# A change to a kernel

A Trainium2 kernel in raw Bass. Each change is traced through the code before it is run; then its result is given, and at the end why.

## The inputs

From the reference program:

~~~python
D_MODEL = 2048
BATCH = 1
SEQ = 256
DEPTH = 1
CHUNK = 64
Q_BLOCK = 128
SB_HEADS = 8
SB_HEAD_DIM = 128
D_SB = SB_HEADS * SB_HEAD_DIM
D_CONV = D_MODEL // 2
CONV_WIDTH = 31
D_FF = 4 * D_MODEL
EPS = 1e-6
IN_SPLITS = (D_SB, D_SB, D_SB, D_CONV, D_CONV, D_MODEL, D_MODEL)
D_IN = sum(IN_SPLITS)
MEM_LEN = 256
RMS_EPS = 1e-6
DN_HEAD_DIM = 128
DN_WIDTH = D_MODEL // 2
DN_HEADS = DN_WIDTH // DN_HEAD_DIM
DN_CONV = 4
DN_CHUNK = 64
RW_HEAD_DIM = 64
RW_WIDTH = D_MODEL - DN_WIDTH
RW_HEADS = RW_WIDTH // RW_HEAD_DIM
RW_DECAY_LORA = 64
RW_AAA_LORA = 64
RW_GATE_LORA = 128
RW_GN_EPS = 64e-5
DN_COLS = 4 * DN_WIDTH + 2 * DN_HEADS
RW_COLS = 3 * RW_WIDTH + RW_DECAY_LORA + RW_AAA_LORA + RW_GATE_LORA
IN_COLS = DN_COLS + RW_COLS
XA_HEADS = 4
XA_HEAD_DIM = 128
XA_WIDTH = XA_HEADS * XA_HEAD_DIM
FFN_HIDDEN = 4 * D_MODEL
_drawn_inputs = setup_inputs
def setup_inputs(seed=0):
    out = dict(first_inputs(seed))
    for name, value in second_inputs(seed + 1).items():
        if name != "x":
            out[name + "_2"] = value
    return out
def setup_inputs(seed=0):
    import zlib
    import numpy as np
    out = dict(_drawn_inputs(seed))
    spreads = {}
    factors = {'g_conv_ln': 3.865,
     'b_conv_ln': 4.654,
     'g_post_mix': 3.362,
     'g_pre_mlp': 3.772,
     'g_post_mlp': 4.06,
     'mix_norm_w_2': 4.854,
     'dn_norm_w_2': 64.0,
     'rw_w2_2': 64.0,
     'rw_a0_2': 5.393,
     'rw_a2_2': 5.964,
     'rw_k_k_2': 64.0,
     'rw_k_a_2': 8.0,
     'rw_ln_w_2': 175.908,
     'rw_ln_b_2': 200.0,
     'xa_norm_w_2': 42.911,
     'mem_norm_w_2': 43.053,
     'ffn_norm_w_2': 35.328,
     'final_norm_w_2': 21.082}
    for name, (base, spread) in spreads.items():
        noise = np.random.default_rng([zlib.crc32(name.encode()), seed]).standard_normal(out[name].shape)
        drawn = base * np.exp(spread * noise) if base else spread * noise
        out[name] = jnp.asarray(drawn.astype(out[name].dtype))
    for name, factor in factors.items():
        out[name] = (out[name] * factor).astype(out[name].dtype)
    return out
~~~

## The kernel

This version passes the check below. Parts that the changes do not touch are left out, as marked.

~~~python
from contextlib import ExitStack
import numpy as np
import concourse.bass as bass
from concourse import mybir
F32 = mybir.dt.float32
F32R = mybir.dt.float32r
ALU = mybir.AluOpType
ACT = mybir.ActivationFunctionType
AX = mybir.AxisListType
P = 128
T = 256
D = 2048
DT = D // P
EPS = 1e-6
PAD = 4
COLS = T + PAD
BW = 256
KG = 4
RING = 4
# ... lines 20 to 24 left out
FF_PIECES = 4
# ... lines 26 to 38 left out
CONSTS = ["ident", "ones", "upto", "before", "before_big", "incl", "ones_head"]
# ... lines 40 to 47 left out
    before = (i[:, None] < i[None, :]).astype(np.float32)
# ... lines 49 to 62 left out
class Gemm:
    def __init__(self, plan, name, w, k, n0, n, x, kind, dst, x_from=0, bias=None, k0=0, apart=P, norm=None):
        self.name, self.w, self.n0, self.x, self.kind, self.dst = name, w, n0, x, kind, dst
        self.k0, self.x_from, self.bias, self.apart, self.norm = k0, x_from, bias, apart, norm
        self.tokens = kind in ("tokens", "tokens add")
        self.kg, self.bw = (KG // 2, 2 * BW) if self.tokens else (KG, BW)
        self.groups = k // (P * self.kg)
        self.blocks = n // self.bw
        self.b0, self.s0, self.sum0, self.sq0 = plan.blocks, plan.slabs, plan.sums, plan.squares
        self.h0 = plan.halves
        plan.halves += 0 if self.tokens else self.blocks
        self.unroll = 4 if self.groups == 1 else 2
        self.turn = self.unroll * self.groups
        plan.blocks += self.blocks
        plan.slabs += self.blocks * self.groups
        plan.sums += self.blocks if kind != "store" and not self.tokens else 0
        plan.squares += self.blocks if kind == "relu2" else 0
        plan.stages.append(self)
        assert self.s0 % RING == 0 and self.turn % RING == 0
    def slab(self, i, block, j):
        o = block * self.groups + j
        return o % RING, self.s0 // RING + i * (self.turn // RING) + o // RING, self.s0 + i * self.turn + o
class Steps:
    def __init__(self, sem, names):
        self.sem, self.names, self.n = sem, names, 0
    def at(self, name, r=0):
        return r * len(self.names) + self.names.index(name) + 1
    def done(self, ins, name, r=0):
# ... lines 91 to 93 left out
    def wait(self, eng, name, r=0):
        eng.wait_ge(self.sem, self.at(name, r))
class Plan:
    def __init__(self):
        self.blocks = self.slabs = self.sums = self.squares = self.halves = 0
        self.stages = []
def build_program(nc, a, out):
    plan = Plan()
    ctx = ExitStack()
    with ctx:
# ... lines 104 to 111 left out
        def sem(name):
            return ctx.enter_context(nc.semaphore(name))
        raw = at("raw", [P, RING, KG, BW], F32)
        hi = at("hi", [P, RING, KG, BW], F32R)
        lo = at("lo", [P, RING, KG, BW], F32R)
        half = at("half", [P, 2, T], F32)
        sq = at("sq", [P, 2, T], F32)
        rs = at("rs", [P, T], F32)
        sq_sum = at("sq_sum", [P, T], F32)
        resid = at("resid", [P, DT, T], F32)
        xa_at = top[0]
        xa = at("xa", [P, DT, 2 * T], F32R)
        xb_at = top[0]
        xb = at("xb", [P, DT, 2 * T], F32R)
        work_at = top[0]
        work = at("work", [P, 64, COLS], F32)
        cst = at("cst", [P, len(CONSTS), P], F32)
        vec = at("vec", [P, NV1 + NV2], F32)
        small = at("small", [P, 144], F32)
# ... lines 131 to 134 left out
        acc = work[:, 32:48].rearrange("p (t n) c -> p t n c", t=2)
        def const(name):
            return cst[:, CONSTS.index(name), :]
        def v1(name, i=0):
            return vec[:, V1[name] + i:V1[name] + i + 1]
        pg = ctx.enter_context(nc.psum_tensor("pg", [P, 2, 2, 2 * T], F32))
        p4 = ctx.enter_context(nc.psum_tensor("p4", [P, 4, 512], F32))
        ps = [p4[:, n] for n in range(4)]
        w_in = a["w_in"]
        TA, TB, TQ, TK, TV, TGS, TGC, TY = 0, 8, 16, 24, 32, 0, 40, 56
# ... lines 145 to 150 left out
        g_wo = Gemm(plan, "w_o", a["w_o"], D, 0, D, xa, "store", (work, 16, PAD))
        g_mk = Gemm(plan, "mem_k", a["xa_wk_2"], D, 0, 512, xb, "scaled", (work, 0, PAD))
        g_mv = Gemm(plan, "mem_v", a["xa_wv_2"], D, 0, 512, xb, "scaled", (work, 4, PAD))
# ... lines 154 to 163 stand in the diff
        resid_in = [sem(f"resid_in{n}") for n in range(4)]
        raw_in = [sem(f"raw_in{n}") for n in range(RING)]
        hi_ready = sem("hi_ready")
        lo_ready = sem("lo_ready")
        slab_used = sem("slab_used")
        half_out = sem("half_out")
        evacuated = sem("evacuated")
        summed = sem("summed")
        squared, rounded, scaled = sem("squared"), sem("rounded"), sem("scaled")
# ... lines 173 to 178 stand in the diff
        glu_sig, glu_u = sem("glu_sig"), sem("glu_u")
        att_z, att_zs, att_ln, att_sp, att_s, att_t = [sem("att_" + n) for n in ("z", "zs", "ln", "sp", "s", "t")]
        att_a, att_vt, att_o, att_hi, att_lo, att_vp = [sem("att_" + n) for n in ("a", "vt", "o", "hi", "lo", "vp")]
        conv_done, merged_hi, merged = sem("conv_done"), sem("merged_hi"), sem("merged")
# ... lines 183 to 189 stand in the diff
                                                                           "kv_out", "kv_in")]
        MEM, MEM_SQ, MEM_SUM, MEM_RS, ADD_TMP = 32, 48, 50, 51, 52
# ... lines 192 to 196 left out
        def act_link(ins):
            seq["act"] += 1
            ins.then_inc(act_seq, 1)
            nc.scalar.wait_ge(act_seq, seq["act"])
        def run_blocks(eng, n, unroll, body, after=None, each=None):
# ... lines 202 to 217 left out
        def load_weights(sp, g, part=0):
# ... lines 219 to 240 left out
        def split_hi_one(act, g, j):
            slot, turn, s = g.slab(0, 0, j)
            act.wait_ge(raw_in[slot], turn * 16 + 16)
            act.wait_ge(slab_used, s + 1)
            nc.scalar.activation(hi[:, slot], raw[:, slot], ACT.Copy).then_inc(hi_ready, 1)
        def split_lo_one(dve, g, j):
            slot, turn, s = g.slab(0, 0, j)
            dve.wait_ge(hi_ready, s + 1)
            nc.vector.tensor_tensor(lo[:, slot], raw[:, slot], hi[:, slot].bitcast(F32), ALU.subtract).then_inc(lo_ready, 1)
        def split_hi(act, g, i, v, each=None, left=0):
# ... lines 251 to 257 left out
        def take_half(act, g, i, v):
# ... lines 259 to 266 left out
            else:
                for t in range(2):
                    c = g.bias + 2 * (i * g.unroll + v) + t
                    ins = nc.scalar.activation(half[:, t], pg[:, par, t, T:2 * T], ACT.Identity,
                                               bias=vec[:, bass.ds(c, 1)])
                ins.then_inc(half_out, 1)
        def gemm_act(act, g, after=None, follows=None, each=None, left=0, after_first=False):
            def block(i, v):
                split_hi(act, g, i, v + 1, each)
                take_half(act, g, i, v)
            run_blocks(act, g.blocks - 1, g.unroll, block, after, each)
            if follows:
                split_hi(act, follows, 0, 0, each, left)
            n = g.blocks - 1
            if after_first:
                after(n)
            take_half(act, g, n // g.unroll, n % g.unroll)
            if after and not after_first:
                after(n)
        def split_lo(dve, g, i, v, each=None, left=0):
# ... lines 287 to 293 left out
        def evacuate(dve, g, i, v):
            t = i * g.unroll + v
            par = (g.b0 + v) % 2
            into, tile, off = g.dst
            if g.tokens:
                dve.wait_ge(slab_used, g.slab(i, v, g.groups - 1)[2] + 1 + RING)
                place = into[:, :, bass.ds(2 * t, 2), off:off + BW]
                sums = pg[:, par].rearrange("p t (n c) -> p t n c", n=2)
# ... lines 302 to 347 left out
        def gemm_dve(dve, g, after=None, follows=None, each=None, left=0):
            def block(i, v):
                split_lo(dve, g, i, v + 1, each)
                evacuate(dve, g, i, v)
            run_blocks(dve, g.blocks - 1, g.unroll, block, after, each)
            if follows:
                split_lo(dve, follows, 0, 0, each, left)
            n = g.blocks - 1
            evacuate(dve, g, n // g.unroll, n % g.unroll)
            if after:
                after(n)
        def tokens_slab(pe, g, par, j, slot, s):
# ... lines 360 to 367 left out
            for k in range(g.kg):
                for t in range(2):
# ... lines 370 to 402 stand in the diff
                k0 = begun if begun and not i and not v else 0
                pe.wait_ge(evacuated, g.b0 + i * g.unroll + v + 1)
                for j in range(g.groups):
                    slot, turn, s = g.slab(i, v, j)
                    pe.wait_ge(hi_ready, s + 1)
                    if waits and of:
                        pe.wait_ge(evacuated, of.b0 + g.kg // 2 * (j + 1) + 2)
                    elif waits:
                        pe.wait_ge(x_ready, x_tiles + KG * (j + 1))
                    if g.tokens:
                        tokens_slab(pe, g, par, j, slot, s)
                        if each:
                            each()
                        continue
                    for t in range(2):
                        c = t * g.apart
                        for k in range(k0, KG):
                            kk = g.x_from + j * KG + k
                            nc.tensor.matmul(pg[:, par, t, :], lhsT=hi[:, slot, k, c:c + P], rhs=g.x[:, kk, :],
                                             start=(j == 0 and k == 0), stop=False)
                    pe.wait_ge(lo_ready, s + 1 + RING)
                    for t in range(2):
                        c = t * g.apart
                        for k in range(k0, KG):
                            kk = g.x_from + j * KG + k
                            ins = nc.tensor.matmul(pg[:, par, t, 0:T], lhsT=lo[:, slot, k, c:c + P],
                                                   rhs=g.x[:, kk, 0:T], start=False,
                                                   stop=(j == g.groups - 1 and k == KG - 1))
                    ins.then_inc(slab_used, 1)
                    if each:
                        each()
            if x_tiles is not None or of:
                for v in range(g.unroll):
                    block(0, v, waits=(v == 0))
                    if after:
                        after(v)
                rest = g.blocks - g.unroll
                run_blocks(pe, rest, g.unroll, lambda i, v: block(i + 1, v),
                           (lambda t: after(t + g.unroll)) if after else None, each)
            else:
                run_blocks(pe, g.blocks, g.unroll, block, after, each)
# ... lines 444 to 457 left out
        def square_tile(act, n, k, src, off, tile0):
            if n or k >= 2:
                act.wait_ge(norm_used, DT * n + k - 1)
            nc.scalar.activation(sq[:, k % 2], src[:, tile0 + k, off:off + T], ACT.Square).then_inc(norm_sq, 1)
        def norm_act(act, n, src, off, tile0, ready, k0=0):
            act_link(nc.scalar.activation(small[:, 140:141], const("ones")[:, 0:1], ACT.Ln))
            for k in range(k0, DT):
                ready(act, k)
                square_tile(act, n, k, src, off, tile0)
            norm_root(act, n)
        def norm_root(act, n):
            if n in POOLED:
                act.wait_ge(norm_sum, POOLED.index(n) + 1)
            else:
# ... lines 472 to 485 stand in the diff
            square = work[:, MEM_SQ + k % 2, PAD:COLS]
            if k >= 2:
# ... lines 488 to 497 left out
        def mem_act(act, k):
# ... lines 499 to 501 left out
            nc.scalar.activation(xb[:, k, 0:T], work[:, MEM + k, PAD:COLS], ACT.Copy,
                                 scale=v2("mem_norm_w_2", k)).then_inc(mem_hi, 1)
# ... lines 504 to 508 left out
        def mem_root_act(act):
# ... lines 510 to 512 left out
            nc.scalar.activation(rs_mem, rs_mem, ACT.Exp, scale=-0.5).then_inc(mem_rs, 1)
        def mem_total(pe):
            pe.wait_ge(mem_sum, DT)
# ... lines 516 to 522 stand in the diff
                if k:
# ... lines 524 to 536 stand in the diff
                nc.scalar.activation(x[:, k, 0:T], tmp[:, k % 2], ACT.Copy).then_inc(norm_hi, 1)
        def gained_act(act, n, m, gain, k):
            nc.scalar.activation(xa[:, k, 0:T], resid[:, k], ACT.Copy, scale=gain(k)).then_inc(norm_hi, 1)
            square_tile(act, n, k, resid, 0, 0)
        def gained_beside_act(act, g, n, m, gain):
            def after(b):
                if b:
                    act.wait_ge(evacuated, g.b0 + b + 2)
                    for k in (2 * b - 2, 2 * b - 1):
                        gained_act(act, n, m, gain, k)
# ... lines 547 to 554 left out
        def root_later(act, n, slabs):
            yield from skip(slabs)
            norm_root(act, n)
            yield
        def total_later(pe, n, slabs):
            yield from skip(slabs)
            norm_total(pe, n)
            yield
# ... lines 563 to 567 left out
        def gained_beside_dve(dve, m, gain):
            def after(b):
                if b >= 2:
                    for k in (2 * b - 4, 2 * b - 3):
                        gained_dve(dve, m, gain, k)
            return after
        xa_gain, ffn_gain = lambda k: v2("xa_norm_w_2", k), lambda k: v2("ffn_norm_w_2", k)
        def norm_pe(pe, n, k0=0, k1=DT):
            for k in range(k0, k1):
                pe.wait_ge(norm_sq, DT * n + k + 1)
                ins = nc.tensor.matmul(ps[0][:, 0:T], lhsT=const("ones"), rhs=sq[:, k % 2],
                                       start=(k == 0), stop=(k == DT - 1))
                ins.then_inc(norm_used, 1)
        def norm_rs_dve(dve, n):
            dve.wait_ge(norm_rs, n + 1)
        def norm_split_dve(dve, m, x, src, off, tile0, gain, x_tiles, tmp=half, k0=0, k1=DT):
# ... lines 584 to 594 left out
        YS = 16
        y4 = lambda q: work[:, YS + 4 * q:YS + 4 * q + 4, PAD:COLS]
        resid4 = lambda q: resid[:, 4 * q:4 * q + 4]
# ... lines 598 to 600 left out
        def y_weight_act(act, k, weight):
            y = work[:, YS + k, PAD:COLS]
            nc.scalar.activation(y, y, ACT.Copy, scale=weight(k)).then_inc(y_weighted, 1)
        def y_beside_act(act, g, e, n, weight):
            def after(m):
                if m:
                    act.wait_ge(evacuated, g.b0 + m + 2)
                    for k in (2 * m - 2, 2 * m - 1):
# ... lines 609 to 620 stand in the diff
                split_hi_one(act, g_dn, 3)
# ... lines 622 to 628 stand in the diff
        def y_add_pool(pool, e, q):
            pool.wait_ge(y_ready, 4 * e + q + 1)
            nc.gpsimd.tensor_tensor(resid4(q), resid4(q), y4(q), ALU.add).then_inc(added_pool, 1)
        def wait_added(eng, e, q):
            if e:
                eng.wait_ge(added_dve, 2 + q + 1)
            else:
                eng.wait_ge(added_pool if q % 2 else added_dve, q // 2 + 1)
        def next_act(act, e, n, q, weight):
            wait_added(act, e, q)
            for k in range(4 * q, 4 * q + 4):
                nc.scalar.activation(xa[:, k, 0:T], resid[:, k], ACT.Copy, scale=weight(k)).then_inc(norm_hi, 1)
            nc.scalar.activation(y4(q), resid4(q), ACT.Square).then_inc(norm_sq, 4)
# ... lines 642 to 662 left out
        def skip(n):
            for _ in range(n):
                yield
        post_mix_w, pre_mlp_w = lambda k: v1("g_post_mix", k), lambda k: v1("g_pre_mlp", k)
        post_mlp_w, mix_w = lambda k: v1("g_post_mlp", k), lambda k: v2("mix_norm_w_2", k)
        x_tmp = work[:, TQ:TQ + 2, PAD:COLS]
        conv_steps = [(c, j) for c in range(8) for j in range(CONV)]
        def conv(dve, lot):
            for c, j in lot:
                acc, x = work[:, TY + c, PAD:COLS], u[:, c, j:j + T]
# ... lines 673 to 685 left out
        both = lambda name: const(name)[:, None, :].to_broadcast([P, 2, P])
# ... lines 687 to 708 left out
                nc.tensor.transpose(ps[2][:, 0:P], v[:, 0:P], const("ident"))
                nc.tensor.transpose(ps[2][:, P:T], v[:, P:T], const("ident")).then_inc(att_vp, 1)
# ... lines 711 to 714 left out
                nc.tensor.matmul(ps[1][:, P:T], lhsT=const("ones"), rhs=la[:, T:3 * P], start=False,
                                 stop=True).then_inc(att_s, 1)
# ... lines 717 to 752 left out
                nc.vector.tensor_tensor(diag(la), diag(la), both("before"), ALU.mult).then_inc(att_sp, 1)
# ... lines 754 to 764 left out
                ins = nc.tensor.matmul(ps[0][:, 0:T], lhsT=const("ones"), rhs=work[:, TY + c, PAD:COLS],
                                       start=(c == 0), stop=(c == 7))
# ... lines 767 to 772 left out
                    ins = nc.tensor.matmul(ps[1][:, 0:T], lhsT=const("ones"), rhs=work[:, 16 + c, PAD:COLS],
                                           start=(c == 0), stop=(c == 7))
                ins.then_inc(ln_var, 1)
        def ln_act(act, m):
# ... lines 777 to 783 left out
            if m == 3:
                act.wait_ge(ln_y, 1)
                for c in range(8):
                    ins = nc.scalar.activation(work[:, 16 + c, PAD:COLS], work[:, TY + c, PAD:COLS], ACT.Sigmoid,
                                               scale=v1("g_conv_ln", c), bias=v1("b_conv_ln", c))
# ... lines 789 to 821 left out
        def merge_dve(dve, m):
# ... lines 823 to 826 left out
            if m < 8:
                dve.wait_ge(evacuated, g_cvo.b0 + m + 3)
                nc.vector.tensor_tensor(pair(gates(TGS), m), pair(gates(TGS), m), pair(gates(TGC), m),
                                        ALU.add).then_inc(merged, 1)
        def blocks_out(eng, g):
            eng.wait_ge(evacuated, g.b0 + g.blocks + 2)
        def v2(name, i=0):
            c = NV1 + V2[name] + i
            return vec[:, c:c + 1]
        w2in = a["w_in_2"]
        DQ, DK, DV, DZ, RR, RK, RV, RL, RG, GA, GB = 0, 8, 16, 24, 32, 40, 48, 56, 57, 58, 59
        g_dn = Gemm(plan, "dn", w2in, D, 0, 1024, xa, "normed", (work, DQ, PAD), norm=4)
# ... lines 839 to 844 left out
        g_oa = Gemm(plan, "w_out dn", a["w_out_2"], D // 2, 0, D, xb, "add", (resid, 0, 0))
        g_ob = Gemm(plan, "w_out rw", a["w_out_2"], D // 2, 0, D, xb, "add", (resid, 0, 0), x_from=8, k0=D // 2)
        g_xq = Gemm(plan, "xa_q", a["xa_wq_2"], D, 0, 512, xa, "normed", (work, 8, PAD), norm=5)
# ... lines 848 to 858 stand in the diff
        masks = over("masks", [P, LEVELS, HALF], "work", 60 * COLS * 4)
        dnc = over("dnc", [P, 24, T], "xb", 0)
# ... lines 861 to 895 left out
        rw_xt = over("rw_xt", [P, 8, P], "xa", 12288)
        rw_mat = {n: over("rw_" + n, [P, 8, P], "xa", 16384 + 4096 * i) for i, n in enumerate(("ba", "ka", "br", "kr"))}
        rw_g2 = over("rw_g2", [P, 1024], "xa", 20480)
# ... lines 899 to 905 stand in the diff
            inv_dve += ([f"m{l + 1}a", f"m{l + 1}b"] if l + 2 < LEVELS else []) + [f"u{l}a", f"u{l}b"]
        inv_act = [f"t{l}{s_}" for l in range(1, LEVELS) for s_ in "ab"] + ["xt"]
# ... lines 908 to 930 left out
                                ins = nc.tensor.matmul(half4(2 * n)[h, m], lhsT=nm[0][h, 4 * n + m], rhs=const("ident")[h, h],
                                                       start=True, stop=True)
# ... lines 933 to 1015 left out
        def conv_dve(dve, m):
            dve.wait_ge(evacuated, dn_block(m) + 3)
            for j in range(4):
                for c in (2 * m, 2 * m + 1):
                    acc = dnc[:, conv_at(m) + c % 2]
# ... lines 1021 to 1075 left out
                ins = nc.tensor.matmul(ps[n].rearrange("p (a b) -> p a b", a=2), lhsT=const("ones"), rhs=l2_sq(4 * b + n),
                                       start=True, stop=True)
# ... lines 1078 to 1092 left out
            L2.dve.done(nc.vector.tensor_tensor(k, k, l2_rn[:, 1:8:2], ALU.mult), "done", b)
# ... lines 1094 to 1173 left out
                nc.tensor.transpose(q2(0, n), col.to_broadcast([P, P]), const("ident"))
            for n, (hh, c) in enumerate(units):
                col = gt[:, 16 + 8 * c + H + hh:16 + 8 * c + H + hh + 1]
                ins = nc.tensor.transpose(q2(2, n), col.to_broadcast([P, P]), const("ident"))
# ... lines 1178 to 1194 left out
                ins = nc.tensor.transpose(q2(2, n), chunk(DV + H + hh, c), const("ident"))
# ... lines 1196 to 1198 left out
                ins = nc.tensor.transpose(q2(0, hh), chunk(DK + H + hh, 0), const("ident"))
# ... lines 1200 to 1341 left out
            DF.dve.done(nc.vector.tensor_tensor(xb[:, 0:8, T:2 * T], dn_o, xb[:, 0:8, 0:T].bitcast(F32), ALU.subtract), "lo")
# ... lines 1343 to 1348 left out
        def step_of(gen):
            return lambda: next(gen, None)
# ... lines 1351 to 1384 left out
                ins = nc.tensor.transpose(out[:, n * P:(n + 1) * P], chunk(RV + 2 * m + n // 2, n % 2), const("ident"))
# ... lines 1386 to 1474 left out
                    ins = nc.vector.tensor_tensor_scan(rw_c[:, c, 1:P + 1], const("ones"), rw_c[:, c, 1:P + 1], 0.0, ALU.mult,
                                                       ALU.add)
# ... lines 1477 to 1521 left out
        MATS = [("ba", rw_a, rw_kk), ("ka", work[:, RK:RK + 8, PAD:COLS], rw_kk), ("br", rw_a, work[:, RR:RR + 8, PAD:COLS]),
# ... lines 1523 to 1676 left out
        def tail_act(act, r):
# ... lines 1678 to 1692 left out
            for j in range(2):
                ins = nc.scalar.activation(rw_st[:, j], st_bank[:, 64 * j:64 * j + 64], ACT.Copy,
                                           scale=fac[:, 2 * r + j:2 * r + j + 1])
# ... lines 1696 to 1776 left out
        RN = Trio("rwn", ["mean", "var", "gate"], ["mid", "y1", "y3", "y4", "lo"], ["sq", "ln", "root", "hi"])
# ... lines 1778 to 1821 left out
            RN.dve.done(nc.vector.tensor_tensor(rw_r, rw_r, all4, ALU.mult), "y4")
# ... lines 1823 to 1950 left out
        def _(sp):
            assert V1["g_pre_mix"] == 0
            sp.dma_start(vec[:, 0:DT], a["vecs"][:, 0:DT]).then_inc(gain_in, 16)
            first = load_weights(sp, g_glu, 1)
            for n in range(4):
                sp.dma_start(resid[:, 4 * n:4 * n + 4], a["x"][:, 4 * n:4 * n + 4]).then_inc(resid_in[n], 16)
                first(n)
            sp.dma_start(vec[:, DT:], a["vecs"][:, DT:]).then_inc(vecs_in, 16)
# ... lines 1959 to 1968 stand in the diff
            pool.wait_ge(resid_in[3], 16)
            pool.dma_start(cst[:, :, :], a["consts"]).then_inc(consts_in, 16)
# ... lines 1971 to 1978 left out
            norm_pool(pool, 1, mem_pairs)
            for q in (1, 3):
# ... lines 1981 to 1987 stand in the diff
                pool.dma_start(rw_lw[h][64:P, :], a["rw_a2_2"][:, 512 * h:512 * h + 512]).then_inc(lora_in, 16)
            for r in range(4):
                rw_pool(pool, r)
            RT.act.wait(pool, "y", 3)
            pool.dma_start(rw_g2[:, :], a["rw_g2_2"]).then_inc(lora_in, 16)
            pool.wait_ge(kv_out, 16)
# ... lines 1994 to 2000 stand in the diff
            act.wait_ge(gain_in, 16)
            for j in range(4):
# ... lines 2003 to 2021 left out
            for c in range(8):
                ins = nc.scalar.activation(work[:, TB + c, PAD:COLS], work[:, TB + c, PAD:COLS], ACT.Sigmoid,
                                           bias=v1("b_in", 32 + c))
# ... lines 2025 to 2065 left out
            norms = post_mix()
            gemm_act(act, g_mk, follows=g_mv, each=step_of(norms))
            gemm_act(act, g_mv, follows=ff1[0], each=step_of(norms))
# ... lines 2069 to 2078 stand in the diff
                yield from skip(3)
                norm_root(act, 4)
# ... lines 2081 to 2096 left out
            gemm_act(act, g_ob, gained_beside_act(act, g_ob, 5, 3, xa_gain), follows=g_xq, left=2, after_first=True)
            gained_rest_act(act, g_ob, 5, 3, xa_gain, g_xq)
            gemm_act(act, g_xq, follows=g_xo, each=step_of(xat_beside_act(act, 5)))
# ... lines 2100 to 2110 stand in the diff
            dve.sem_inc(slab_used, RING)
            dve.sem_inc(evacuated, 2)
# ... lines 2113 to 2117 left out
            def first_norm():
                yield from fold_steps(dve, 0, 0)
                yield from skip(11)
                for k in range(DT + 2):
# ... lines 2122 to 2125 left out
                    if k < DT:
                        if k >= 2:
                            dve.wait_ge(x_ready, DT + k - 1)
                        nc.vector.scalar_tensor_tensor(out=x_tmp[:, k % 2], in0=resid[:, k], scalar=v1("g_pre_mix", k),
                                                       in1=rs[:, :], op0=ALU.mult, op1=ALU.mult).then_inc(norm_nx, 1)
# ... lines 2131 to 2144 left out
            def beside(m):
# ... lines 2146 to 2184 left out
            gemm_dve(dve, g_mv, follows=ff1[0], each=step_of(norms))
            rest_of(norms)
            def up_fold():
# ... lines 2188 to 2203 stand in the diff
                fold(dve, 2, 4)
                yield
# ... lines 2206 to 2237 left out
            gemm_dve(dve, g_xo, gained_beside_dve(dve, 4, ffn_gain), follows=ff2[0], left=2)
            for k in range(DT - 4, DT):
                if k == DT - 2:
# ... lines 2241 to 2252 stand in the diff
                yield from skip(5)
                pe.wait_ge(consts_in, 16)
# ... lines 2255 to 2278 left out
            gemm_pe(pe, g_mk, x_tiles=64, each=step_of(norms))
            gemm_pe(pe, g_mv, each=step_of(norms))
# ... lines 2281 to 2288 stand in the diff
                yield
            gemm_pe(pe, g_dn, x_tiles=96, each=step_of(mix_total()))
# ... lines 2291 to 2300 left out
            DF.dve.wait(pe, "lo")
# ... lines 2302 to 2304 left out
            RN.dve.wait(pe, "lo")
            gemm_pe(pe, g_ob)
            gemm_pe(pe, g_xq, x_tiles=112, each=step_of(xat_beside_pe(pe, 5)))
# ... lines 2308 to 2317 stand in the diff
    from concourse import mybir as _mybir
    from concourse.bass_utils import run_bass_kernel_spmd as _run
# ... lines 2320 to 2323 left out
    arrays = {
        "x": _np.ascontiguousarray(_np.asarray(inputs["x"])[0].T.reshape(DT, P, T).transpose(1, 0, 2)),
        "consts": constants().reshape(P, len(CONSTS), P),
# ... lines 2327 to 2332 stand in the diff
                 "xa_wv_2", "xa_wo_2", "ffn_w1_2", "ffn_w2_2", "rw_w2_2", "rw_a2_2", "rw_g2_2"):
        arrays[name] = _np.asarray(inputs[name])[0]
# ... lines 2335 to 2341 stand in the diff
~~~

## The check

Each version is built for the chip and then run in the instruction-level simulator with its race detector on. The run must end, and the outputs must be finite and agree with the reference within bounds. A version can fail by a data race, a semaphore race, a deadlock, NaN or inf, wrong values, a read of memory that it has not written, or a refusal by the build. The simulator fills memory that was never written with NaN and refuses most reads of bytes that still belong to an earlier tile.

## Change 1, to the kernel above

~~~diff
--- before.py
+++ after.py
@@ -154,10 +154,7 @@
         ff1 = []
         for p in range(FF_PIECES):
             up = Gemm(plan, f"up{p}", a["w_up"], D, p * D, D, xa, "relu2", (xb, 0, 0), norm=2)
-            if p + 1 < FF_PIECES:
-                down = Gemm(plan, f"down{p}", a["w_down"], D, 0, D, xb, "tokens add" if p else "tokens", (acc, 0, PAD), k0=p * D)
-            else:
-                down = Gemm(plan, f"down{p}", a["w_down"], D, 0, D, xb, "add", (work, 16, PAD), k0=p * D)
+            down = Gemm(plan, f"down{p}", a["w_down"], D, 0, D, xb, "tokens add" if p else "tokens", (acc, 0, PAD), k0=p * D)
             ff1 += [up, down]
         consts_in, vecs_in, gain_in = sem("consts_in"), sem("vecs_in"), sem("gain_in")
         first_hi, half_zero = sem("first_hi"), sem("half_zero")
@@ -173,6 +170,7 @@
         x_ready = sem("x_ready")
         norm_sq, norm_used, norm_sum = sem("norm_sq"), sem("norm_used"), sem("norm_sum")
         norm_rs, norm_nx, norm_hi = sem("norm_rs"), sem("norm_nx"), sem("norm_hi")
+        token_sum, token_sd, token_inverse = sem("token_sum"), sem("token_sd"), sem("token_inverse")
         y_weighted, y_ready, added_dve, added_pool, folded = [sem(n) for n in ("y_weighted", "y_ready", "added_dve", "added_pool",
                                                                                 "folded")]
         dve_seq, act_seq = sem("dve_seq"), sem("act_seq")
@@ -183,7 +181,8 @@
         gate_sb, gate_cv = sem("gate_sb"), sem("gate_cv")
         ln_sum, ln_mid, ln_sq, ln_var, ln_std = [sem("ln_" + n) for n in ("sum", "mid", "sq", "var", "std")]
         ln_y, ln_sig, ln_f, ln_hi = [sem("ln_" + n) for n in ("y", "sig", "f", "hi")]
-        out_ready, out_done = sem("out_ready"), sem("out_done")
+        out_weighted, out_act, out_dve, out_done = [sem("out_" + n) for n in ("weighted", "act", "dve", "done")]
+        final_in = sem("final_in")
         masks_in, mem_in = sem("masks_in"), sem("mem_in")
         acc_turned, acc_added = sem("acc_turned"), sem("acc_added")
         mem_sq, mem_sum, mem_rs, mem_hi, kv_out, kv_in = [sem(n) for n in ("mem_sq", "mem_sum", "mem_rs", "mem_hi",
@@ -370,33 +369,6 @@
                     ins = nc.tensor.matmul(pg[:, par, t, :], lhsT=g.x[:, j * g.kg + k, t * P:(t + 1) * P],
                                            rhs=wide(lo[:, slot])[:, k], start=False, stop=(last and k == g.kg - 1))
             ins.then_inc(slab_used, 1)
-        def acc_pe(pe, e, g):
-            yield from skip(8)
-            for q in range(4):
-                if not q:
-                    blocks_out(pe, g)
-                    pe.wait_ge(consts_in, 16)
-                if q >= 2:
-                    pe.wait_ge(acc_added, 4 * e + q - 1)
-                for n in range(4):
-                    for t in range(2):
-                        c = PAD + n % 2 * P
-                        ins = nc.tensor.transpose(p4[:, 2 * (q % 2) + n // 2, (n % 2) * T + t * P:(n % 2) * T + (t + 1) * P],
-                                                  acc[:, t, 2 * q + n // 2, c:c + P], const("ident"))
-                ins.then_inc(acc_turned, 1)
-                yield from skip(3)
-        def acc_dve(dve, e):
-            yield from skip(5)
-            for q in range(4):
-                dve.wait_ge(acc_turned, 4 * e + q + 1)
-                x = p4[:, 2 * (q % 2):2 * (q % 2) + 2, :].rearrange("p a (b c) -> p (a b) c", b=2)
-                if e:
-                    nc.vector.tensor_tensor(resid4(q), resid4(q), x, ALU.add).then_inc(acc_added, 1)
-                else:
-                    nc.vector.tensor_copy(y4(q), x).then_inc(acc_added, 1)
-                yield from skip(3)
-            dve.wait_ge(acc_added, 4 * e + 4)
-            yield
         def gemm_pe(pe, g, after=None, x_tiles=None, of=None, each=None, begun=0):
             def block(i, v, waits=False):
                 par = (g.b0 + v) % 2
@@ -472,14 +444,8 @@
                 act.wait_ge(norm_used, DT * (n + 1))
             act_link(nc.scalar.activation(rs[:, :], ps[0][:, 0:T], ACT.Ln, scale=1.0 / D, bias=EPS))
             nc.scalar.activation(rs[:, :], rs[:, :], ACT.Exp, scale=-0.5).then_inc(norm_rs, 1)
-        def squares_beside(act, g, n, src, off, tile0):
-            def after(m):
-                if m:
-                    act.wait_ge(evacuated, g.b0 + m + 2)
-                    for k in (2 * m - 2, 2 * m - 1):
-                        square_tile(act, n, k, src, off, tile0)
-            return after
-        POOLED = tuple(range(8))
+        POOLED = (0, 1, 2, 4, 5, 6)
+        BY_TOKEN = (3, 7)
         def mem_pool(pool, k):
             if not k:
                 pool.wait_ge(mem_in, 16)
@@ -516,7 +482,8 @@
             nc.tensor.matmul(ps[1][:, 0:T], lhsT=const("ones"), rhs=work[:, MEM_SUM, PAD:COLS], start=True,
                              stop=True).then_inc(mem_sum, 1)
         def norm_pool(pool, n, each=None):
-            for k in range(DT):
+            sums = len([m for m in POOLED if m < n])
+            for k in range(DT - 2 if n in BY_TOKEN else DT):
                 if each:
                     each(k)
                 pool.wait_ge(norm_sq, DT * n + k + 1)
@@ -524,13 +491,94 @@
                     pool.wait_ge(norm_used, DT * n + k)
                     ins = nc.gpsimd.tensor_tensor(sq_sum[:, :], sq_sum[:, :], sq[:, k % 2], ALU.add)
                 else:
-                    if POOLED.index(n):
-                        pool.wait_ge(norm_sum, POOLED.index(n))
+                    if sums:
+                        pool.wait_ge(norm_sum, sums)
                     ins = nc.gpsimd.tensor_copy(sq_sum[:, :], sq[:, 0])
                 ins.then_inc(norm_used, 1)
         def norm_total(pe, n):
             pe.wait_ge(norm_used, DT * (n + 1))
             nc.tensor.matmul(ps[0][:, 0:T], lhsT=const("ones"), rhs=sq_sum[:, :], start=True, stop=True).then_inc(norm_sum, 1)
+        xm = small[:, 120:136]
+        token_tot, token_std, token_inv = small[:, 128:130], small[:, 136:138], small[:, 138:140]
+        def warm(n, bank=None):
+            for _ in range(n):
+                nc.tensor.matmul(ps[3][:, 0:T] if bank is None else bank[:, 0:T], lhsT=const("ones"), rhs=cst[:, 0:2], start=True, stop=True)
+        def token_squares(m):
+            for t in range(2):
+                y = YS + 4 * m + 2 * t
+                ins = nc.scalar.activation(work[:, y:y + 2, PAD:COLS], acc[:, t, 2 * m:2 * m + 2, PAD:COLS], ACT.Square,
+                                           accum_out=xm[:, 4 * t + m:4 * t + m + 1])
+            return ins
+        def token_beside_act(act, g):
+            def after(m):
+                if m:
+                    act.wait_ge(evacuated, g.b0 + m + 2)
+                    token_squares(m - 1)
+                if m == g.blocks - 1:
+                    if g is ff1[-1]:
+                        split_hi_one(act, g_dn, 2)
+                    act_link(nc.scalar.activation(small[:, 140:141], const("ones")[:, 0:1], ACT.Sqrt))
+            return after
+        def token_std_act(act, g, n):
+            blocks_out(act, g)
+            token_squares(g.blocks - 1).then_inc(norm_sq, DT)
+            act.wait_ge(token_sum, BY_TOKEN.index(n) + 1)
+            nc.scalar.activation(token_std, token_tot, ACT.Sqrt, scale=1.0 / D, bias=EPS).then_inc(token_sd, 1)
+        def token_inverse_dve(dve, n):
+            dve.wait_ge(norm_sq, DT * (n + 1))
+            nc.vector.tensor_reduce(token_tot, xm[:, 0:8].rearrange("p (t m) -> p t m", t=2), AX.X,
+                                    ALU.add).then_inc(token_sum, 1)
+            dve.wait_ge(token_sd, BY_TOKEN.index(n) + 1)
+            nc.vector.reciprocal(token_inv, token_std).then_inc(norm_rs, 1)
+            dve.wait_ge(norm_rs, n + 1)
+        token_diag = work[:, 48:50, PAD:PAD + P]
+        turned_bank = lambda q: p4[:, 2 * (q % 2):2 * (q % 2) + 2, :]
+        def token_diag_dve(dve):
+            for t in range(2):
+                ins = nc.vector.tensor_scalar(token_diag[:, t], const("ident"), token_inv[:, t:t + 1], None, ALU.mult)
+            ins.then_inc(norm_used, DT)
+        def acc_turn_pe(pe, q):
+            pe.wait_ge(norm_used, DT * 4)
+            if q >= 2:
+                wait_added(pe, 1, q - 2)
+            for n in range(4):
+                for t in range(2):
+                    o, c = n % 2 * T + t * P, PAD + n % 2 * P
+                    ins = nc.tensor.matmul(turned_bank(q)[:, n // 2, o:o + P], lhsT=acc[:, t, 2 * q + n // 2, c:c + P],
+                                           rhs=token_diag[:, t], start=True, stop=True)
+            ins.then_inc(acc_turned, 1)
+        def acc_add_dve(dve, q, weight):
+            dve.wait_ge(acc_turned, q + 1)
+            for n in range(4):
+                o, k = n % 2 * T, 4 * q + n
+                ins = nc.vector.scalar_tensor_tensor(out=resid[:, k], in0=turned_bank(q)[:, n // 2, o:o + T], scalar=weight(k),
+                                                     in1=resid[:, k], op0=ALU.mult, op1=ALU.add)
+            ins.then_inc(added_dve, 1)
+        def resid_turn_pe(pe):
+            for q in range(4):
+                if q >= 2:
+                    pe.wait_ge(acc_added, q - 1)
+                for t in range(2):
+                    for n in range(4):
+                        ins = nc.tensor.transpose(turned_bank(q)[:, t, n * P:(n + 1) * P], resid[:, 4 * q + n, t * P:(t + 1) * P],
+                                                  const("ident"))
+                ins.then_inc(acc_turned, 1)
+                yield from skip(3)
+        def resid_turn_act(act):
+            for q in range(4):
+                act.wait_ge(acc_turned, 4 + q + 1)
+                nc.scalar.activation(acc[:, :, 2 * q:2 * q + 2, PAD:COLS],
+                                     turned_bank(q).rearrange("p t (n c) -> p t n c", n=2), ACT.Copy).then_inc(acc_added, 1)
+                yield from skip(3)
+        outs = work[:, 0:16].rearrange("p (t n) c -> p t n c", t=2)
+        final_row = work[:, 48:56]
+        def final_weight_dve(dve, g, m):
+            dve.wait_ge(evacuated, g.b0 + m + 3)
+            if not m:
+                dve.wait_ge(final_in, 16)
+            w = final_row[:, None, 2 * m:2 * m + 2, PAD:COLS].to_broadcast([P, 2, 2, T])
+            nc.vector.tensor_tensor(outs[:, :, 2 * m:2 * m + 2, PAD:COLS], acc[:, :, 2 * m:2 * m + 2, PAD:COLS], w,
+                                    ALU.mult).then_inc(out_weighted, 1)
         def norm_split_act(act, m, x, tmp=half, k0=0, k1=DT):
             for k in range(k0, k1):
                 act.wait_ge(norm_nx, DT * m + k + 1)
@@ -609,12 +657,13 @@
                         y_act(act, e, n, k, weight)
             return after
         def y_rest_act(act, g, e, n, weight):
-            act_link(nc.scalar.activation(small[:, 140:141], const("ones")[:, 0:1], ACT.Ln))
-            if e:
-                split_hi_one(act, g_dn, 2)
+            if not e:
+                act_link(nc.scalar.activation(small[:, 140:141], const("ones")[:, 0:1], ACT.Ln))
             blocks_out(act, g)
             for k in (DT - 2, DT - 1):
                 square_tile(act, n, k, work, PAD, YS)
+            if e:
+                token_std_act(act, n)
             for k in (DT - 2, DT - 1):
                 y_weight_act(act, k, weight)
             if e:
@@ -622,7 +671,8 @@
         def y_scale_dve(dve, e, q, n):
             norm_rs_dve(dve, n)
             dve.wait_ge(y_weighted, DT * e + 4 * q + 4)
-            nc.vector.tensor_tensor(y4(q), y4(q), rs[:, None, :].to_broadcast([P, 4, T]), ALU.mult).then_inc(y_ready, 1)
+            root = rs
+            nc.vector.tensor_tensor(y4(q), y4(q), root[:, None, :].to_broadcast([P, 4, T]), ALU.mult).then_inc(y_ready, 1)
         def y_add_dve(dve, e, q):
             dve.wait_ge(y_ready, 4 * e + q + 1)
             nc.vector.tensor_tensor(resid4(q), resid4(q), y4(q), ALU.add).then_inc(added_dve, 1)
@@ -848,11 +898,8 @@
         g_xo = Gemm(plan, "xa_o", a["xa_wo_2"], 512, 0, D, xb, "add", (resid, 0, 0))
         ff2 = []
         for p in range(FF_PIECES):
-            ff2 += [Gemm(plan, f"w1_{p}", a["ffn_w1_2"], D, p * D, D, xa, "relu2", (xb, 0, 0), norm=6)]
-            if p + 1 < FF_PIECES:
-                ff2 += [Gemm(plan, f"w2_{p}", a["ffn_w2_2"], D, 0, D, xb, "tokens add" if p else "tokens", (acc, 0, PAD), k0=p * D)]
-            else:
-                ff2 += [Gemm(plan, f"w2_{p}", a["ffn_w2_2"], D, 0, D, xb, "add", (resid, 0, 0), k0=p * D)]
+            ff2 += [Gemm(plan, f"w1_{p}", a["ffn_w1_2"], D, p * D, D, xa, "relu2", (xb, 0, 0), norm=6),
+                    Gemm(plan, f"w2_{p}", a["ffn_w2_2"], D, 0, D, xb, "tokens add", (acc, 0, PAD), k0=p * D)]
         def over(name, shape, region, byte):
             start = {"xa": xa_at, "xb": xb_at, "work": work_at}[region]
             return at(name, shape, F32, start + byte)
@@ -899,7 +946,6 @@
         xs = over("xs", [P, 8, T], "work", 16 * COLS * 4)
         xp = over("xp", [P, 8, T], "work", 16 * COLS * 4 + 8192)
         xv = over("xv", [P, 4, 2, P], "work", 16 * COLS * 4 + 16384)
-        xm = small[:, 120:136]
         inv_pe = [x + s_ for l in range(LEVELS) for x in ([f"t{l}", f"u{l}"] if l else ["t0"]) for s_ in "ab"]
         inv_dve = ["m0a", "m0b", "m1a", "u0a", "m1b", "u0b"]
         for l in range(1, LEVELS):
@@ -1959,10 +2005,11 @@
             load_weights(sp, g_glu, 2)
             for g in plan.stages[1:]:
                 load_weights(sp, g)
-            for n in range(4):
-                sp.wait_ge(out_ready, 4 * n + 4)
-                sp.dma_start(out.rearrange("(k p) t -> p k t", p=P)[:, 4 * n:4 * n + 4],
-                             work[:, 4 * n:4 * n + 4, PAD:COLS]).then_inc(out_done, 16)
+            for h in range(2):
+                for t, scaled_ in enumerate((out_act, out_dve)):
+                    sp.wait_ge(scaled_, h + 1)
+                    sp.dma_start(out.rearrange("(t p) (n c) -> p t n c", p=P, c=BW)[:, t, 4 * h:4 * h + 4],
+                                 outs[:, t, 4 * h:4 * h + 4, PAD:COLS]).then_inc(out_done, 16)
             sp.wait_ge(out_done, 64)
         @block.gpsimd
         def _(pool):
@@ -1981,7 +2028,6 @@
                 y_add_pool(pool, 0, q)
             blocks_out(pool, g_mv)
             pool.dma_start(a["kv"], work[:, 0:8, PAD:COLS]).then_inc(kv_out, 16)
-            norm_pool(pool, 3)
             pool.wait_ge(dn_silu, 12)
             for h in range(2):
                 pool.dma_start(rw_lw[h][0:64, :], a["rw_w2_2"][:, 512 * h:512 * h + 512]).then_inc(lora_in, 16)
@@ -1994,7 +2040,8 @@
             pool.dma_start(work[:, 0:8, PAD:COLS], a["kv"]).then_inc(kv_in, 16)
             norm_pool(pool, 5)
             norm_pool(pool, 6)
-            norm_pool(pool, 7)
+            RN.dve.wait(pool, "lo")
+            pool.dma_start(final_row[:, :, PAD:COLS], a["final_row"]).then_inc(final_in, 16)
         @block.scalar
         def _(act):
             nc.scalar.preload_act_table(ACT.Copy)
@@ -2069,10 +2116,10 @@
             rest_of(norms)
             root = root_later(act, 2, 3)
             for g, n in zip(ff1, ff1[1:] + [g_dn]):
-                gemm_act(act, g, y_beside_act(act, g, 1, 3, post_mlp_w) if g is ff1[-1] else None, follows=n,
+                gemm_act(act, g, token_beside_act(act, g) if g is ff1[-1] else None, follows=n,
                          each=step_of(root) if g is ff1[0] else None, left=2 if n is g_dn else 0, after_first=n is g_dn)
-            y_rest_act(act, ff1[-1], 1, 3, post_mlp_w)
-            norm_root(act, 3)
+            split_hi_one(act, g_dn, 3)
+            token_std_act(act, ff1[-1], 3)
             for q in range(4):
                 next_act(act, 1, 4, q, mix_w)
             def mix_root():
@@ -2100,11 +2147,20 @@
             xat_act(act)
             gemm_act(act, g_xo, gained_beside_act(act, g_xo, 6, 4, ffn_gain), follows=ff2[0], left=2, after_first=True)
             gained_rest_act(act, g_xo, 6, 4, ffn_gain, ff2[0])
-            root = root_later(act, 6, 2)
+            def ffn_steps():
+                yield from root_later(act, 6, 2)
+                yield from skip(10)
+                yield from resid_turn_act(act)
+            root = ffn_steps()
             for g, n in zip(ff2, ff2[1:] + [None]):
-                gemm_act(act, g, squares_beside(act, g, 7, resid, 0, 0) if g is ff2[-1] else None, follows=n,
-                         after_first=g is ff2[-1], each=step_of(root) if g is ff2[0] else None)
-            norm_act(act, 7, resid, 0, 0, lambda e, k: blocks_out(e, ff2[-1]), DT - 2)
+                gemm_act(act, g, token_beside_act(act, g) if g is ff2[-1] else None, follows=n,
+                         each=step_of(root) if g is ff2[0] else None)
+            token_std_act(act, ff2[-1], 7)
+            norm_rs_dve(act, 7)
+            act.wait_ge(out_weighted, 4)
+            for h in range(2):
+                x = outs[:, 0, 4 * h:4 * h + 4, PAD:COLS]
+                nc.scalar.activation(x, x, ACT.Copy, scale=token_inv[:, 0:1]).then_inc(out_act, 1)
         @block.vector
         def _(dve):
             dve.sem_inc(lo_ready, RING)
@@ -2188,16 +2244,14 @@
                 fold(dve, 1, 2)
                 yield
             for g, n in zip(ff1, ff1[1:] + [g_dn]):
-                beside = up_fold() if g is ff1[0] else acc_dve(dve, 0) if g is ff1[-2] else None
-                gemm_dve(dve, g, follows=n, left=2 if n is g_dn else 0, each=step_of(beside) if beside else None)
-            for j in (2, 3):
-                split_lo_one(dve, g_dn, j)
-            y_scale_dve(dve, 1, 0, 3)
-            y_add_dve(dve, 1, 0)
+                gemm_dve(dve, g, follows=n, left=1 if n is g_dn else 0, each=step_of(up_fold()) if g is ff1[0] else None)
+            split_lo_one(dve, g_dn, 3)
+            token_inverse_dve(dve, 3)
+            token_diag_dve(dve)
+            acc_add_dve(dve, 0, post_mlp_w)
             for q in range(1, 4):
-                y_scale_dve(dve, 1, q, 3)
+                acc_add_dve(dve, q, post_mlp_w)
                 next_dve(dve, 2, q - 1, mix_w)
-                y_add_dve(dve, 1, q)
             next_dve(dve, 2, 3, mix_w)
             dve.wait_ge(kv_out, 16)
             def mix_fold():
@@ -2241,12 +2295,22 @@
                     split_lo_one(dve, ff2[0], 2)
                 gained_dve(dve, 4, ffn_gain, k)
             split_lo_one(dve, ff2[0], 3)
+            def ffn_steps():
+                yield from skip(27)
+                dve.wait_ge(acc_added, 4)
+                yield
+            def final_beside(m):
+                if m:
+                    final_weight_dve(dve, ff2[-1], m - 1)
             for g, n in zip(ff2, ff2[1:] + [None]):
-                gemm_dve(dve, g, follows=n, each=step_of(acc_dve(dve, 1)) if g is ff2[-2] else None)
-            norm_rs_dve(dve, 7)
-            for k in range(DT):
-                nc.vector.scalar_tensor_tensor(out=work[:, k, PAD:COLS], in0=resid[:, k], scalar=v2("final_norm_w_2", k),
-                                               in1=rs[:, :], op0=ALU.mult, op1=ALU.mult).then_inc(out_ready, 1)
+                gemm_dve(dve, g, final_beside if g is ff2[-1] else None, follows=n,
+                         each=step_of(ffn_steps()) if g is ff2[0] else None)
+            final_weight_dve(dve, ff2[-1], ff2[-1].blocks - 1)
+            token_inverse_dve(dve, 7)
+            dve.wait_ge(out_weighted, 4)
+            for h in range(2):
+                x = outs[:, 1, 4 * h:4 * h + 4, PAD:COLS]
+                nc.vector.tensor_scalar(x, x, token_inv[:, 1:2], None, ALU.mult).then_inc(out_dve, 1)
         @block.tensor
         def _(pe):
             def first_norm():
@@ -2281,8 +2345,13 @@
             rest_of(norms)
             gemm_pe(pe, ff1[0], x_tiles=80, each=step_of(total_later(pe, 2, 4)))
             for n, g in enumerate(ff1[1:]):
-                gemm_pe(pe, g, of=None if n % 2 else ff1[n], each=step_of(acc_pe(pe, 0, ff1[-3])) if g is ff1[-2] else None)
-            norm_total(pe, 3)
+                gemm_pe(pe, g, of=None if n % 2 else ff1[n])
+            pe.wait_ge(consts_in, 16)
+            warm(8)
+            for q in range(4):
+                acc_turn_pe(pe, q)
+                if q:
+                    warm(4, pg[:, 0, 0])
             def mix_total():
                 yield from skip(4)
                 norm_total(pe, 4)
@@ -2308,10 +2377,13 @@
             xat_pe(pe)
             XA_.dve.wait(pe, "lo1")
             gemm_pe(pe, g_xo, each=lambda: None, begun=2)
-            gemm_pe(pe, ff2[0], x_tiles=128, each=step_of(total_later(pe, 6, 2)))
+            def ffn_steps():
+                yield from total_later(pe, 6, 2)
+                yield from skip(9)
+                yield from resid_turn_pe(pe)
+            gemm_pe(pe, ff2[0], x_tiles=128, each=step_of(ffn_steps()))
             for n, g in enumerate(ff2[1:]):
-                gemm_pe(pe, g, of=None if n % 2 else ff2[n], each=step_of(acc_pe(pe, 1, ff2[-3])) if g is ff2[-2] else None)
-            norm_total(pe, 7)
+                gemm_pe(pe, g, of=None if n % 2 else ff2[n])
 def kernel(**inputs):
     import numpy as _np
     import concourse.bacc as _bacc
@@ -2327,6 +2399,7 @@
         "masks": level_masks(),
         "vecs": _np.concatenate([tiles(inputs[n]) for n, _ in VEC1 + VEC2], axis=1),
         "mem": _np.asarray(inputs["mem_2"])[0].T.reshape(DT, P, T).transpose(1, 0, 2),
+        "final_row": _np.broadcast_to(_np.asarray(inputs["final_norm_w_2"]).reshape(1, 8, BW), (P, 8, BW)),
         "dn_ab": _np.stack([_np.asarray(inputs[n])[0] for n in ("dn_a_log_2", "dn_dt_bias_2")], axis=1),
     }
     for name in ("w_in", "w_sb_out", "w_conv_out", "w_o", "w_up", "w_down", "w_in_2", "w_out_2", "xa_wq_2", "xa_wk_2",
@@ -2335,7 +2408,7 @@
     arrays = {k: _np.ascontiguousarray(v) for k, v in arrays.items()}
     aps = {k: nc.dram_tensor(k, v.shape, _mybir.dt.from_np(v.dtype), kind="ExternalInput").ap() for k, v in arrays.items()}
     aps["kv"] = nc.dram_tensor("kv", (P, 8, T), F32, kind="Internal").ap()
-    out = nc.dram_tensor("out", (D, T), F32, kind="ExternalOutput").ap()
+    out = nc.dram_tensor("out", (T, D), F32, kind="ExternalOutput").ap()
     build_program(nc, aps, out)
     r = _run(nc, [arrays], core_ids=[0])
-    return _np.ascontiguousarray(r.results[0]["out"].T).reshape(1, T, D)
+    return _np.ascontiguousarray(r.results[0]["out"]).reshape(1, T, D)
~~~

### Trace

1. Hunks in order.
- `ff1` last down becomes "tokens add" into `acc`.
- New sems `token_*`, `out_*`, `final_in`.
- `acc_pe`, `acc_dve`, `squares_beside` removed. `POOLED` = (0,1,2,4,5,6).
- `norm_pool` waits on `sums`.
- `xm` = small 120:136 moves up; new helpers: `token_tot` small 128:130, `token_std` 136:138, `token_inv` 138:140, `token_diag` work 48:50, `final_row` work 48:56, `outs` work 0:16, `turned_bank` p4 banks 0-1 / 2-3, `warm` into ps[3] or pg[:,0,0].
- `y_rest_act`, `y_scale_dve` edited.
- `ff2` downs all "tokens add".
- SP output DMAs reshaped. Pool drops norms 3 and 7 and loads `final_row`.
- ACT, DVE and PE streams rewired. `out` becomes (T, D).

2. Norm counters. Norm 3: `norm_sq` gets +16 from `token_squares(...).then_inc(norm_sq, DT)`, 48→64. `norm_used` gets +16 from `token_diag_dve`, 48→64, which meets `pe.wait_ge(norm_used, DT * 4)`. `norm_rs` goes 3→4 by the reciprocal. `norm_sum`: norm 4 now waits `POOLED.index(4)+1` = 4, and `norm_total` runs for 0,1,2,4, so the count is 4. `norm_pool(5)` has sums = 4 and (6) has sums = 5, both consistent. Norm 7: `norm_sq` 112→128, `norm_rs` 8. `acc_turned` takes 1..4 in ff1 and 5..8 in ff2, matching `4 + q + 1`. `y_rest_act` with e=1 has a call with a missing argument, but only its e=1 caller is removed and the branch is not reached from any printed line. The counters balance.

3. Token squares, ff1. A tokens Gemm has bw 512, so 4 blocks. `after(m)` waits `evacuated >= b0+m+2`. With the +2 seed, that means blocks up to m-1 are evacuated, so `acc[:, t, 2(m-1):2m]` is complete. Writes go to work 16+4m+2t, that is 16..31, and to `xm` columns 4t+m = 0..7 (small 120..127), disjoint from `token_tot` at 128. The reduce waits `norm_sq >= 64`, carried by the last square. The Trainium skill, "PSUM — Partial Sum Buffer", gives the ScalarE queue as strict FIFO. Sqrt waits `token_sum`, the reciprocal waits `token_sd`, and `dve.wait_ge(norm_rs, n + 1)` orders the pointer-scalar read in `token_diag_dve`. The chain is semaphore-linked throughout.

4. Slab pre-splitting for `g_dn`. ACT uses `left=2`, then `split_hi_one` 2 inside `after(3)` (with `after_first`, after `split_hi(follows)`), then 3. DVE uses `left=1`, so it splits lo 0..2 before evacuating the last block. Is lo 2 cyclic with ACT? hi 2 needs only `evacuated >= b0+5`, blocks up to 2, which `gemm_dve` evacuates before `split_lo(follows)`. It also needs `slab_used`, from PE work in block 3, whose `evacuated >= b0+4` wait is already met. hi 3 precedes `blocks_out` and needs only PE. No cycle arises.

5. `warm(8)` writes ps[3][:, 0:256] after `consts_in`. `warm(4, pg[:,0,0])` first runs after `acc_turn_pe(1)`, behind `norm_used >= 64`, which follows all evacuations through `blocks_out`. So pg is free. The last reader of ps[3] before this point lies in lines left out. `acc_turn_pe(1)` overwrites bank 3 with `start=True` on the same engine, and the skill page above states that matmuls complete in program order. Each 128-column matmul is single-shot, so clearing written-bits harms no accumulation.

6. `acc_turn_pe` and `acc_add_dve`. q=0 writes banks 0-1 and q=1 writes banks 2-3. q=2 waits `added_dve >= 3`, the release of q=0's read (2 increments come from e=0). q=3 waits 4. The product is acc[tok, feat]ᵀ·diag, giving [feat, tok] scaled by token. n%2 selects column half `c`, n//2 the tile 2q+n//2, so feature tile 4q+n matches k. DVE has one PSUM input plus a pointer scalar, which is legal. `next_act` writes `y4(q)` after `wait_added`. `norm_total(4)` later writes ps[0]; it waits for norm 4's squares, which follow `wait_added(3)`. These accesses are ordered.

7. The removed `acc_pe` carried `blocks_out` and `consts_in`. The first is replaced by the `norm_used` chain and the second is kept. The old norm-3 pool sum is gone, and `sq_sum` reuse in norm 4 lies in unprinted lines.

8. `resid_turn_pe` inside ff2[0]. It reads `resid` after PE has waited on `x_ready` for the gained tiles, which follow the `g_xo` evacuations. Does the q=0 transpose into bank 0 race ACT's `norm_root(6)` read of ps[0]? It has no direct wait. `norm_total(6)` falls at slab step 3, `yield` ends that step, and skip(9) puts q=0 at about step 13. ACT's root runs at its step 3, counted one block (4 slabs) ahead, about `split_hi` of slab 6. PE's `hi_ready` wait for slabs 7 and up then follows the Ln, which `act_link` has completed. The transitive order holds.

9. ACT side. `act.wait_ge(acc_turned, 5)` comes at step 3+10+1 = 14, about slab 17. hi of slab 17 needs `slab_used` for slab 13, so PE has done about 13 slabs. PE's q=0 needs only hi up to slab 12 or 13, already issued. q=2 waits `acc_added >= 1` at PE step 21, and ACT gave it at step 14. The steps run 14, 18, 22, 26 on ACT and 13, 17, 21, 25 on PE, all inside 32 slabs (ACT also counts the follower's slabs). There is no deadlock. These steps depend on `run_blocks` unrolling in Python when `each` is given; that code is left out.

10. `acc` seeded by ACT, then "tokens add" by DVE. `dve.wait_ge(acc_added, 4)` comes at step 28 of ff2[0], before any evacuation of ff2[1]. ACT's q=3 needs PE slab 25, whose lo precedes DVE step 28. The layout `p t (n c)` puts features 512q..512q+511 into acc tiles 2q, 2q+1, which is correct. The RW stage's use of work 32:48 finished before `g_ob`, through `RN.dve.wait(pe, "lo")` and `acc_turned`.

11. `final_row`. The pool DMA into work 48:56 (RV tiles) waits RN "lo", the last DVE step, and comes after `norm_pool(6)`. That is behind the `g_xo` evacuations, so attention is finished too. `final_in` gates the first read. `outs` (work 0:16) is written in ff2[-1], long after the kv and q readers. The squares go to work 16..31 and the DVE reads acc alongside ACT reads only, so nothing overlaps.

12. Tail. `final_weight_dve(m)` waits `b0+m+3`. `final_beside` covers m = 0..2 and the explicit call covers 3, so `out_weighted` = 4. ACT scales t=0 after `norm_rs >= 8` and `out_weighted >= 4`. DVE scales t=1 after the same waits. The regions are disjoint. The SP waits `out_act` or `out_dve` at h+1, each with a single producer. Four DMAs make 64. Rewriting `xm` and `token_*` for norm 7 follows earlier readers through the same chains, and the cross-attention use of `xm` ended before `g_xo`. `evacuate` for tokens waits only on `slab_used`, and ff2[-1] has no follower.

13. Weighing. No printed line yields a certain fault. The riskiest new access is the bank-0 transpose in `resid_turn_pe` against `norm_root(6)`, closed by `pe.wait_ge(hi_ready, s + 1)` behind `act_link`. Next is `warm(8)` on ps[3], whose prior reader is unprinted. The forecast is a pass, with a data race as the residual risk.

Verdict before the run: it passes the check (chance of passing: 62 in 100).

### Result

The version passed the check. It also gave the right result on a Trainium2 chip.

## Why change 1 passed

A near version failed with a data race:

~~~text
PsumBankConflict: PSUM bank conflict (core 0): DVE READ(p4) and the earlier PE WRITE(p4) both use PSUM bank 7, partitions 0-31, and nothing orders them: the earlier instruction is PE instruction #7305 and engine DVE is only synchronized with PE instructions through #7303.
Prior Instruction I-18552 :  PE Matmult out=[dt.float32@p4_set+1536:[[2048, 128], [1, 256]]] in=[dt.float32@cst_60_set:[[896, 128], [1, 256]], dt.float32@cst_60_set+128:[[896, 128], [1, 128]]] start_tensor_calc=True stop_tensor_calc=True tile_size=(128, 128) tile_position=(0, 0) 
[cut]
~~~

From that version to this one:

~~~diff
--- before.py
+++ after.py
@@ -501,7 +501,7 @@
         xm = small[:, 120:136]
         token_tot, token_std, token_inv = small[:, 128:130], small[:, 136:138], small[:, 138:140]
-        def warm(n):
+        def warm(n, bank=None):
             for _ in range(n):
-                nc.tensor.matmul(ps[3][:, 0:T], lhsT=const("ones"), rhs=cst[:, 0:2], start=True, stop=True)
+                nc.tensor.matmul(ps[3][:, 0:T] if bank is None else bank[:, 0:T], lhsT=const("ones"), rhs=cst[:, 0:2], start=True, stop=True)
         def token_squares(m):
             for t in range(2):
@@ -2351,6 +2351,6 @@
             for q in range(4):
                 acc_turn_pe(pe, q)
-                if q == 1:
-                    warm(2)
+                if q:
+                    warm(4, pg[:, 0, 0])
             def mix_total():
                 yield from skip(4)
~~~

The weakest place was the `warm` matmuls between the `acc_turn_pe` groups. `p4` follows the four banks of `pg`, so `ps[3]` is the message's bank 7 (`p4_set+1536` = 3 × 512). `turned_bank(1)` covers `p4` banks 2 and 3.

In the near version `if q == 1: warm(2)` wrote `ps[3][:, 0:T]` just after the matmul that increments `acc_turned` to 2. The DVE read of that bank in `acc_add_dve` at q = 1 waits on PE only for that count. That fits the message: DVE is synchronized through #7303, and the writer #7305 is two PE instructions later, with `cst` operands. The write also overlaid the columns of feature tile 6.

The rule is in the message and in the Trainium skill, "PSUM — Partial Sum Buffer": two engines on one bank × quadrant with nothing ordering them can overlap in time, and where they do the chip returns an error and wrong data.

`warm(4, pg[:, 0, 0])` keeps it right. That bank's readers finished before `norm_used` reached 64, through `blocks_out`, `norm_sq` and `token_diag_dve`. The next user, `g_dn`, is PE itself and restarts with `start=(j == 0 and k == 0)`. The remaining `warm(8)` on `ps[3]` precedes all four `acc_turned` increments of this stage, so the DVE waits cover it.

The trace in hindsight. Steps 5 and 6 decided it: `pg` is free behind `norm_used >= 64`, and the turned banks are gated by `acc_turned` and `added_dve`. Steps 9 and 10 miscount the turns. Each q ends in `yield from skip(3)` with no further `yield`, so the turns are three steps apart: 13, 16, 19, 22 on PE and 14, 17, 20, 23 on ACT. PE's q = 2 falls at step 19, not 21, and its q = 3 at step 22, not 25. The conclusions of both steps still hold. The ranking in step 13 missed the sharper risk: it put the bank-0 transpose first and tied `warm` to an unprinted earlier reader, not to the DVE read of `turned_bank(1)`. Steps 5, 7 and 9 rested on left-out lines and said so. Steps 8 and 11 also rested on left-out lines: which slab each step falls on, and which instructions last read work 48:56. The clean race-detector run settles those doubts, the prior reader of `ps[3]` and the transpose against `norm_root(6)` among them, for the simulator.

To carry over. When filler matmuls are placed between PE groups that another engine evacuates, work out the PSUM bank they write. If they are issued after the increment that the reader waits on, and before PE is ordered after that reader's release, the bank × quadrant they write must be one the reader does not touch and whose earlier readers are already ordered before them.
